# Two-layer transformer with differential and neighbourhood attention and routed experts

A Trainium2 kernel in raw Bass, and a series of changes to it. Each change is traced through the code, then its result is given.

The kernel runs two layers over a prompt group and a sample group of 128 rows each, with one instruction stream per engine and hand-placed buffers. In each layer the tensor engine computes modulation, projections, attention, the router and a shared expert, and then enters a loop of `count` visits, each covering one pair of experts and 64 slots per expert. Banks 0 to 3 of `PS` accumulate the layer's expert output, bank 4 takes gate and up products and half of the down product, bank 5 takes gathered rows, bank 6 takes slot data and the other half, and bank 7 takes the transposed `hid`. The scalar engine copies each down product into `yhi`, the vector engine puts the remainder into `ylo`, and the next `scatter` adds both to banks 0 to 3. Only semaphores order the engines, and those named in `LOOP` are separate for each layer.

## The inputs

The reference program's inputs, by name, type and shape:

~~~text
x_prompt: float32 [1, 128, 1024]
x_sample: float32 [1, 128, 1024]
cache_diff_k: float32 [1, 2, 128, 4, 128]
cache_diff_v: float32 [1, 2, 128, 4, 128]
cache_na_k: float32 [1, 2, 128, 4, 64]
cache_na_v: float32 [1, 2, 128, 4, 64]
c: float32 [1, 1024]
c_ctx: float32 [1024]
w_ada: float32 [2, 1024, 6144]
b_ada: float32 [2, 6144]
g_pre_mix: float32 [2, 1024]
g_post_mix: float32 [2, 1024]
g_pre_ffn: float32 [2, 1024]
g_post_ffn: float32 [2, 1024]
w_in: float32 [2, 1024, 2560]
w_out: float32 [2, 1024, 1024]
diff_lambda: float32 [2, 4, 64]
g_diff: float32 [2, 128]
na_bias: float32 [2, 4, 15, 31]
pool_w: float32 [2, 4, 64, 64]
pool_scale: float32 [2, 256]
w_router: float32 [2, 1024, 64]
b_router: float32 [2, 64]
w_gate: float32 [2, 64, 1024, 256]
w_up: float32 [2, 64, 1024, 256]
w_down: float32 [2, 64, 256, 1024]
ws_gate: float32 [2, 1024, 256]
ws_up: float32 [2, 1024, 256]
ws_down: float32 [2, 256, 1024]
~~~

## The kernel

This version passes the check below. Parts that the changes do not touch are left out, as marked.

~~~python
import math
from contextlib import ExitStack
import numpy as np
import concourse.bass as bass
from concourse import mybir
D = 1024
DEPTH = 2
T = 128
NG = 2
PAST = 128
P = 128
KT = D // P
DA_H, DA_QK, DA_V = 4, 64, 128
DA_W = DA_H * DA_V
NA_H, NA_DIM = 4, 64
NA_W = NA_H * NA_DIM
NA_ROWS, NA_COLS, GRID_W = 8, 16, 64
WINDOWS = (2, 4, 8, 16)
POOL_CH = 64
IN_COLS = 3 * DA_W + 3 * NA_W + len(WINDOWS) * POOL_CH
NA_AT = 3 * DA_W
POOL_AT = NA_AT + 3 * NA_W
N_EXP, F = 64, 256
FT = F // P
N_EXP_GROUPS, TOP_GROUPS = 8, 4
ROUTED_SCALE = 2.5
EPS = 1e-6
NEG = -1e30
HALF = 512
SLOTS = 64
PAIRS = N_EXP // 2
ROUNDS = NG * T // SLOTS
VISITS = PAIRS * ROUNDS
NULL = VISITS
BIG = 3e38
ADA = 6
VECS = ADA + 4
ITEM = 12288
GU, DN = 4096, 8192
WOUT_AT, TEMP_AT = 16384, 12288
SHARED_AT, SHARED_DN_AT = 12288, 16384
def const_layout():
    at, where = 0, {}
    for name, n in (("ident", P), ("cos", 64), ("sin", 32), ("band", 4 * P), ("before", 64),
                    ("slot", SLOTS), ("row", 1), ("visit", VISITS), ("earlier", P)):
        where[name] = (at, n)
        at += n
    return where, at
def program(nc, io):
    f32, f32r, bf16, i32 = mybir.dt.float32, mybir.dt.float32r, mybir.dt.bfloat16, mybir.dt.int32
    ALU, ACT, AX = mybir.AluOpType, mybir.ActivationFunctionType, mybir.AxisListType
    where, n_const = const_layout()
    base = 16512
    cursor = [base]
    def sb(name, shape, dt=f32, at=None):
        size = int(np.prod(shape[1:])) * (2 if dt == bf16 else 4)
        size = (size + 31) // 32 * 32
        start = cursor[0] if at is None else at
        if at is None:
            cursor[0] += size
        assert start + size <= 229344, (name, start + size)
        return nc.alloc_sbuf_tensor_at(name, shape, dt, offset=start)
    W = sb("weights", [P, 2 * ITEM])
# ... lines 64 to 85 left out
    U = sb("U", [P, NG, IN_COLS])
# ... lines 87 to 116 left out
    RK = sb("slot_of", [P, NG, 2 * (VISITS + 1)])
# ... lines 118 to 151 left out
    C = {k: const[:, a:a + n] for k, (a, n) in where.items()}
    ident = C["ident"]
    ctx = ExitStack()
    with ctx:
        PS = ctx.enter_context(nc.psum_tensor("PS", [P, 8, HALF], f32))
        def sem(name):
            return ctx.enter_context(nc.semaphore(name))
# ... lines 159 to 172 left out
        sd_mm, sd_max, sd_exp, comb_ready = sem("sd_mm"), sem("sd_max"), sem("sd_exp"), sem("comb_ready")
        wt_mm, wt_a, wt_d, pv_mm = sem("wt_mm"), sem("wt_a"), sem("wt_d"), sem("pv_mm")
        oa_sq, oa_ms, oa_root = sem("oa_sq"), sem("oa_ms"), sem("oa_root")
        pt_mm, pt_ready, pm_mm = sem("pt_mm"), sem("pt_ready"), sem("pm_mm")
        ns_mm, ns_max, ns_exp = sem("ns_mm"), sem("ns_max"), sem("ns_exp")
        nwt_mm, nwt_a, nwt_d, npv_mm, cat_done = sem("nwt_mm"), sem("nwt_a"), sem("nwt_d"), sem("npv_mm"), sem("cat_done")
        wo_mm, resid = sem("wo_mm"), sem("resid")
        x_hi, x_rest, x_mid, x3_ready = sem("x_hi"), sem("x_rest"), sem("x_mid"), sem("x3_ready")
        rlog_mm, s_ready, mask_ready, rank_mm = sem("rlog_mm"), sem("s_ready"), sem("mask_ready"), sem("rank_mm")
        item_ready, item_mm, table_ready = sem("item_ready"), sem("item_mm"), sem("table_ready")
        sh_mm, sh_silu, sh_hid, sht_mm, shT_ready = sem("sh_mm"), sem("sh_silu"), sem("sh_hid"), sem("sht_mm"), sem("shT_ready")
        sp_passed = sem("sp_passed")
        shd_mm, y_zero, acc_done = sem("shd_mm"), sem("y_zero"), sem("acc_done")
        LOOP = ("picked", "ga_mm", "xg_a", "xg_d", "gu_mm", "silu_done", "hid_done", "ht_mm", "hidT_done",
                "put_mm", "slots_done", "down_mm", "yhi_done", "ylo_done", "sc_mm",
                "gu_in0", "gu_in1", "dn_in0", "dn_in1")
        L = [{n: sem(f"{n}_{l}") for n in LOOP} for l in range(DEPTH)]
        block = ctx.enter_context(nc.Block())
        def rows(w):
            return w.rearrange("(p j) n -> p (j n)", p=P)
        def load_pair(sp, l, buf, expert, names=("w_gate", "w_up", "w_down")):
            at = buf * ITEM
            gu = W[:, at:at + 2 * GU].rearrange("p (e g n) -> p e g n", e=2, g=2)
            dn = W[:, at + DN:at + ITEM].rearrange("p (e n) -> p e n", e=2)
            for name in names:
                dst, done = {"w_gate": (gu[:, :, 0, :], "gu_in"), "w_up": (gu[:, :, 1, :], "gu_in"), "w_down": (dn, "dn_in")}[name]
                src = io[name][l, bass.ds(expert, 2), :, :].rearrange("e (p j) n -> p e (j n)", p=P)
                sp.dma_start(dst, src).then_inc(L[l][f"{done}{buf}"], 16)
        @block.sync
        def _(sp):
            sp.dma_start(c_in[:, 0, :], io["c_ctx"].rearrange("(p j) -> p j", p=P)).then_inc(c_loaded, 16)
            sp.dma_start(c_in[:, 1, :], io["c"][0, :].rearrange("(p j) -> p j", p=P)).then_inc(c_loaded, 16)
            for l in range(DEPTH):
                if l:
                    sp.wait_ge(acc_done, l)
                for i in range(ADA):
                    slot = i % 3
                    if i >= 3:
                        sp.wait_ge(ada_mm, ADA * l + i - 2)
                    dst = W[:, slot * 8192:(slot + 1) * 8192].rearrange("p (j n) -> p j n", j=KT)
                    src = io["w_ada"][l].rearrange("(p j) n -> p j n", p=P)[:, :, i * D:(i + 1) * D]
                    sp.dma_start(dst, src).then_inc(ada_in[slot], 16)
                    if l == 0 and i == 0:
                        sp.dma_start(const[:, :], io["const"]).then_inc(const_in, 16)
                        sp.dma_start(x[:, 0, :], io["x_prompt"][0]).then_inc(x_in, 16)
                        sp.dma_start(x[:, 1, :], io["x_sample"][0]).then_inc(x_in, 16)
                for part, need in enumerate((4, 5, 5, 6)):
                    sp.wait_ge(ada_mm, ADA * l + need)
                    a = part * 2 * IN_COLS
                    sp.dma_start(W[:, a:a + 2 * IN_COLS], rows(io["w_in"][l])[:, a:a + 2 * IN_COLS]).then_inc(win_in, 16)
                sp.wait_ge(u_mm, 10 * (l + 1))
                sp.dma_start(W[:, WOUT_AT:WOUT_AT + KT * D], rows(io["w_out"][l])).then_inc(wout_in, 16)
                load_pair(sp, l, 0, 0)
                sp.wait_ge(wo_mm, NG * (l + 1))
                for k, name in enumerate(("ws_gate", "ws_up")):
                    a = SHARED_AT + k * KT * F
                    sp.dma_start(W[:, a:a + KT * F], rows(io[name][l])).then_inc(shared_in, 16)
                sp.dma_start(W[:, SHARED_DN_AT:SHARED_DN_AT + FT * D], rows(io["ws_down"][l])).then_inc(shared_dn_in, 16)
                sp.wait_ge(shd_mm, l + 1)
                load_pair(sp, l, 1, 2)
                sp.wait_ge(table_ready, l + 1)
                count = sp.value_load(n_visits[0:1, 0:1], min_val=PAIRS, max_val=VISITS)
                with sp.Fori(2, count, 2) as i:
                    for b in range(2):
                        visit = sp.value_load(visits[0:1, bass.ds(i + b, 1)], min_val=0, max_val=NULL)
                        expert = sp.snap((visit & (PAIRS - 1)) * 2)
                        sp.wait_ge(L[l]["gu_mm"], i + (b - 1))
                        sp.sem_inc(sp_passed, 1)
                        load_pair(sp, l, b, expert, ("w_gate", "w_up"))
                        sp.wait_ge(L[l]["down_mm"], i * 2 + 2 * (b - 1))
                        sp.sem_inc(sp_passed, 1)
                        load_pair(sp, l, b, expert, ("w_down",))
            for g, name in enumerate(("y_prompt", "y_sample")):
                sp.wait_ge(resid, 2 * NG * DEPTH)
                sp.dma_start(io[name][0], x[:, g, :]).then_inc(y_out, 16)
            sp.wait_ge(y_out, 32)
            sp.wait_ge(kv_out, 64 * DEPTH)
        @block.gpsimd
        def _(pool):
            for l in range(DEPTH):
                if l:
                    pool.wait_ge(resid, 2 * NG * l)
                for q in range(4):
                    src = io["vec_rows"][l].rearrange("v (a n) -> v a n", a=2)[:, q % 2, :]
                    pool.dma_start(vecs[32 * q:32 * q + 32, :, :], src.partition_broadcast(32)).then_inc(vecs_in, 16)
                def small(dst, src):
                    pool.dma_start(dst, src).then_inc(small_in, 16)
                small(cdk[:, :], io["cache_diff_k"][0, l].rearrange("t h d -> t (h d)"))
                small(cdv[:, :], io["cache_diff_v"][0, l].rearrange("t h d -> t (h d)"))
                small(cnk[:, :], io["cache_na_k"][0, l].rearrange("t h d -> t (h d)"))
                small(cnv[:, :], io["cache_na_v"][0, l].rearrange("t h d -> t (h d)"))
                small(nab[:, :, :], io["na_bias_grid"][l])
                for par in range(2):
                    small(poolw[64 * par:64 * par + 64, :, :],
                          io["pool_w"][l].rearrange("(a b) c d -> b c a d", b=2)[par])
                small(pscale[:, :], io["pool_scale"][l].partition_broadcast(P))
                small(gd[:, :], io["g_diff"][l].partition_broadcast(P))
                small(lam4[:, :, :], io["diff_lambda"][l].partition_broadcast(P))
                for part in range(2):
                    for k in range(3):
                        if part == 0:
                            pool.wait_ge(mod_ready, ADA * l + k + 1)
                        elif k == 0:
                            pool.wait_ge(mod_ready, ADA * (l + 1))
                            pool.wait_ge(h_ready, NG * (2 * l + 1))
                        elif k == 2:
                            pool.wait_ge(resid, NG * (2 * l + 1))
                        for g in range(NG):
                            for a in range(2):
                                q = 64 * g + 32 * a
                                nc.gpsimd.partition_broadcast(mb[:, k, g, a * HALF:(a + 1) * HALF],
                                                              modv[q:q + 1, 3 * part + k, :]).then_inc(bcast, 1)
                    if part == 0:
                        pool.wait_ge(u_a, 5 * (l + 1))
                        for name, at, n in (("new_diff_k", DA_W, DA_W), ("new_diff_v", 2 * DA_W, DA_W),
                                            ("new_na_k", NA_AT + NA_W, NA_W), ("new_na_v", NA_AT + 2 * NA_W, NA_W)):
                            pool.dma_start(io[name][0, l].rearrange("t h d -> t (h d)"), U[:, 0, at:at + n]).then_inc(kv_out, 16)
                pool.wait_ge(kv_out, 64 * (l + 1))
                pool.wait_ge(wo_mm, NG * (l + 1))
                pool.wait_ge(h_ready, NG * (2 * l + 2))
                pool.dma_start(wr[:, :, :], rows(io["w_router"][l]).rearrange("p (j e) -> p j e", j=KT)).then_inc(router_in, 16)
                pool.dma_start(brt[:, :], io["b_router"][l].partition_broadcast(P)).then_inc(router_in, 16)
        @block.tensor
        def _(pe):
            mm = nc.tensor.matmul
            def transpose_rows(g, banks):
                for j in range(KT):
                    src = h[:, g, :].rearrange("t (p j) -> t j p", j=KT)[:, j, :]
                    last = nc.tensor.transpose(PS[:, banks + j // 4, (j % 4) * P:(j % 4 + 1) * P], src, ident)
                last.then_inc(tr_mm, 1)
            def hT_wait(r, g):
                pe.wait_ge(hT_a, NG * r + g + 1)
                pe.wait_ge(hT_d, NG * r + g + 1)
            def attention(l, g):
                n = NG * l + g + 1
                K = T * (1 + g)
# ... lines 309 to 312 left out
                for k in range(12):
                    if k < 8:
                        src = rot[:, k * P:(k + 1) * P] if g else U[:, 0, k * P:(k + 1) * P]
                    else:
                        src = U[:, g, NA_AT + (k - 8) * P:NA_AT + (k - 7) * P]
                    last = nc.tensor.transpose(PS[:, k // 4, (k % 4) * P:(k % 4 + 1) * P], src, ident)
                last.then_inc(qk_mm, 1)
                pe.wait_ge(qk_a, n)
                pe.wait_ge(qk_d, n)
                if g:
                    pe.wait_ge(ct_ready, l + 1)
                for hh in range(DA_H):
                    for m in range(2):
                        r0 = 64 * m
                        if g == 0:
                            last = mm(PS[:, 3 + m, hh * T:(hh + 1) * T], qkT[r0:r0 + 64, hh, :], qkT[r0:r0 + 64, 4 + hh, :], start=True, stop=True)
                        else:
                            bank, col = 3 + 2 * m + hh // 2, (hh % 2) * K
                            mm(PS[:, bank, col:col + T], qkT[r0:r0 + 64, hh, :], qkT[r0:r0 + 64, 4 + hh, :], start=True, stop=True)
                            last = mm(PS[:, bank, col + T:col + K], qkT[r0:r0 + 64, hh, :], cacheT[r0:r0 + 64, hh, :], start=True, stop=True)
                last.then_inc(sd_mm, 1)
                for w in range(4):
                    last = mm(PS[64 * (w % 2):64 * (w % 2) + 64, 7, (w // 2) * T:(w // 2 + 1) * T],
                              U[:, g, POOL_AT + w * POOL_CH:POOL_AT + (w + 1) * POOL_CH],
                              C["band"][:, w * P:(w + 1) * P], start=True, stop=True)
                last.then_inc(pt_mm, 1)
                pe.wait_ge(comb_ready, n)
# ... lines 340 to 383 left out
            for l in range(DEPTH):
                S = L[l]
                if l:
                    pe.wait_ge(resid, 2 * NG * l)
                for i in range(ADA):
                    pe.wait_ge(ada_in[i % 3], 16 * (2 * l + i // 3 + 1))
                    w = W[:, (i % 3) * 8192:(i % 3 + 1) * 8192].rearrange("p (j n) -> p j n", j=KT)
                    for j in range(KT):
                        for q in range(4):
                            last = mm(PS[32 * q:32 * q + 32, i, :], cb[:, q // 2, j, :],
                                      w[:, j, (q % 2) * HALF:(q % 2 + 1) * HALF], start=j == 0, stop=j == KT - 1,
                                      tile_position=(0, 32 * q))
                    last.then_inc(ada_mm, 1)
                pe.wait_ge(const_in, 16)
                pe.wait_ge(mod_ready, ADA * (l + 1))
                for g in range(NG):
                    pe.wait_ge(h_ready, NG * 2 * l + g + 1)
                    transpose_rows(g, 2 * g)
                hT_wait(3 * l, 1)
                pe.wait_ge(win_in, 64 * (l + 1))
                for k in range(10):
                    n, g = k // 2, k % 2
                    if k >= 8:
                        pe.wait_ge((u_a, u_d)[g], 5 * l + 1)
                    for j in range(KT):
                        last = mm(PS[:, (4 + k) % 8, :], hT[:, j, g, :],
                                  W[:, j * IN_COLS + n * HALF:j * IN_COLS + (n + 1) * HALF], start=j == 0, stop=j == KT - 1)
                    last.then_inc(u_mm, 1)
                pe.wait_ge(u_a, 5 * (l + 1))
                pe.wait_ge(u_d, 5 * (l + 1))
                pe.wait_ge(small_in, 160 * (l + 1))
                for k in range(6):
                    src = cdk[:, k * P:(k + 1) * P] if k < 4 else cnk[:, (k - 4) * P:(k - 3) * P]
                    last = nc.tensor.transpose(PS[:, 6 + k // 4, (k % 4) * P:(k % 4 + 1) * P], src, ident)
                last.then_inc(ct_mm, 1)
                pe.wait_ge(ct_ready, l + 1)
                attention(l, 0)
                attention(l, 1)
                for g in range(NG):
                    pe.wait_ge(cat_done, NG * l + g + 1)
                    transpose_rows(g, 2 * g)
                hT_wait(3 * l + 1, 1)
                pe.wait_ge(wout_in, 16 * (l + 1))
                for g in range(NG):
                    for n in range(2):
                        for j in range(KT):
                            last = mm(PS[:, 4 + 2 * g + n, :], hT[:, j, g, :],
                                      W[:, WOUT_AT + j * D + n * HALF:WOUT_AT + j * D + (n + 1) * HALF],
                                      start=j == 0, stop=j == KT - 1)
                    last.then_inc(wo_mm, 1)
                for g in range(NG):
                    pe.wait_ge(h_ready, NG * (2 * l + 1) + g + 1)
                    transpose_rows(g, 2 * g)
                hT_wait(3 * l + 2, 1)
                pe.wait_ge(router_in, 32 * (l + 1))
                for g in range(NG):
                    for j in range(KT):
                        last = mm(PS[:, 7, g * N_EXP:(g + 1) * N_EXP], hT[:, j, g, :], wr[:, j, :], start=j == 0, stop=j == KT - 1)
                last.then_inc(rlog_mm, 1)
                pe.wait_ge(shared_in, 32 * (l + 1))
                wsg = W[:, SHARED_AT:SHARED_AT + 2 * KT * F].rearrange("p (g j n) -> p g j n", g=2, j=KT)
                for g in range(NG):
# ... lines 446 to 459 left out
                mm(PS[:, 7, 256:320], ones[:, :], maskb[:, 0, :], start=True, stop=False)
                mm(PS[:, 7, 256:320], ones[:, :], maskb[:, 1, :], start=False, stop=True).then_inc(rank_mm, 1)
                pe.wait_ge(shT_ready, l + 1)
                pe.wait_ge(shared_dn_in, 16 * (l + 1))
                for g in range(NG):
                    for n in range(2):
                        for j in range(FT):
                            last = mm(PS[:, 2 * g + n, :], shT[:, g, j, :],
                                      W[:, SHARED_DN_AT + j * D + n * HALF:SHARED_DN_AT + j * D + (n + 1) * HALF],
                                      start=j == 0, stop=j == FT - 1, skip_group_check=True)
                last.then_inc(shd_mm, 1)
                pe.wait_ge(item_ready, l + 1)
                mm(PS[0:1, 7, 320:448], item[:, 0:1], ident, start=True, stop=True).then_inc(item_mm, 1)
                def gather(u, half):
                    for j in range(4):
                        jj = 4 * half + j
                        for g in range(NG):
                            for part in range(3):
                                last = mm(PS[:, 5, j * P:(j + 1) * P], x3[:, g, part, jj, :], pick[:, u % 2, g, 0:P],
                                          start=(g, part) == (0, 0), stop=(g, part) == (1, 2), skip_group_check=True)
                    last.then_inc(S["ga_mm"], 1)
                def scatter_prep(u):
                    for g in range(NG):
                        nc.tensor.transpose(PS[:, 6, 64 * g:64 * (g + 1)].bitcast(bf16), pick[:, u % 2, g, 0:P], ident16[:, :])
                    for g in range(NG):
                        last = mm(PS[:, 6, 128:134], pick[:, u % 2, g, 0:P], pick[:, u % 2, g, P:P + 6],
                                  start=g == 0, stop=g == NG - 1, skip_group_check=True)
                    last.then_inc(S["put_mm"], 1)
                def scatter(u):
                    for g in range(NG):
                        for part, y in enumerate((yhi, ylo)):
                            for n in range(2):
                                last = mm(PS[:, 2 * g + n, :], put[:, u % 2, g * T:(g + 1) * T], y[:, n * HALF:(n + 1) * HALF],
                                          start=False, stop=False, skip_group_check=True)
                    last.then_inc(S["sc_mm"], 1)
                def gate_up(b, js):
                    w = W[:, b * ITEM:b * ITEM + 2 * GU].rearrange("p (e g j n) -> p e g j n", e=2, g=2, j=KT)
                    for j in js:
                        for e in range(2):
                            last = mm(PS[64 * e:64 * e + 64, 4, :].rearrange("p (a n) -> p a n", a=2),
                                      xgT[:, b, j, 64 * e:64 * e + 64], w[:, e, :, j, :],
                                      start=j == 0, stop=j == KT - 1, skip_group_check=True)
                    return last
                pe.wait_ge(x3_ready, NG * (l + 1))
                pe.wait_ge(table_ready, l + 1)
                count = pe.value_load(n_visits[0:1, 0:1], min_val=PAIRS, max_val=VISITS)
                pe.wait_ge(S["picked"], 1)
                gather(0, 0)
                scatter_prep(0)
                pe.wait_ge(S["xg_a"], 1)
                gather(0, 1)
                pe.wait_ge(S["picked"], 2)
                pe.wait_ge(S["xg_d"], 1)
                gather(1, 0)
                pe.wait_ge(y_zero, 3 * (l + 1))
                with pe.Fori(0, count, 2) as i:
                    for b in range(2):
                        pe.wait_ge(S[f"gu_in{b}"], i * 16 + 32)
                        pe.wait_ge(S["xg_a"], i + (b + 1))
                        pe.wait_ge(S["xg_d"], i + (b + 1))
                        pe.wait_ge(S["ylo_done"], i * 2 + 2 * b)
                        gate_up(b, range(4))
                        pe.wait_ge(S["xg_a"], i + (b + 2))
                        gather(b + 1, 1)
                        gate_up(b, range(4, KT)).then_inc(S["gu_mm"], 1)
                        pe.wait_ge(S["slots_done"], i + (b + 1))
                        scatter(b + 1)
                        scatter_prep(b + 1)
                        pe.wait_ge(S["hid_done"], i + (b + 1))
                        for j in range(FT):
                            src = hid[:, :].rearrange("t (p j) -> t j p", j=FT)[:, j, :]
                            last = nc.tensor.transpose(PS[:, 7, j * P:(j + 1) * P], src, ident)
                        last.then_inc(S["ht_mm"], 1)
                        pe.wait_ge(S["hidT_done"], i + (b + 1))
                        pe.wait_ge(S["slots_done"], i + (b + 2))
                        pe.wait_ge(S[f"dn_in{b}"], i * 8 + 16)
                        w = W[:, b * ITEM + DN:(b + 1) * ITEM].rearrange("p (e j n) -> p e j n", e=2, j=FT)
                        for n, bank in enumerate((6, 4)):
                            for j in range(FT):
                                for e in range(2):
                                    last = mm(PS[64 * e:64 * e + 64, bank, :], hidT[:, j, 64 * e:64 * e + 64],
                                              w[:, e, j, n * HALF:(n + 1) * HALF], start=j == 0, stop=j == FT - 1,
                                              skip_group_check=True)
                            last.then_inc(S["down_mm"], 1)
                        pe.wait_ge(S["picked"], i + (b + 3))
                        pe.wait_ge(S["xg_d"], i + (b + 2))
                        gather(b, 0)
                pe.wait_ge(S["ylo_done"], count * 2)
                scatter(1)
                pe.wait_ge(S["sc_mm"], count + 1)
                mm(PS[0:1, 7, 0:1], ident[:, 0:1], ident[:, 0:1], start=True, stop=True).then_inc(acc_done, 1)
        @block.scalar
        def _(act):
            run = nc.scalar.activation
            def rows_out(r):
                for g in range(NG):
                    act.wait_ge(tr_mm, NG * r + g + 1)
                    run(hT[:, 0:4, g, :], PS[:, 2 * g, :].rearrange("p (j t) -> p j t", j=4), ACT.Copy).then_inc(hT_a, 1)
            def norm_squares(q, src):
                for g in range(NG):
                    run(h[:, g, :], src(g), ACT.Square, accum_out=ss[:, g:g + 1]).then_inc(squares, 1)
                act.wait_ge(ms_ready, q + 1)
                run(rstd[:, 0:NG], rstd[:, 0:NG], ACT.Sqrt).then_inc(root_ready, 1)
            def attention(l, g):
                n = NG * l + g + 1
                K, nb = T * (1 + g), 1 + g
                act.wait_ge(qk_mm, n)
                run(qkT[:, 0:4, :], PS[:, 0, :].rearrange("p (k t) -> p k t", k=4), ACT.Copy)
                run(qkT[:, 8:12, :], PS[:, 2, :].rearrange("p (k t) -> p k t", k=4), ACT.Copy).then_inc(qk_a, 1)
                act.wait_ge(pt_mm, n)
                run(pooledT, PS[:, 7, 0:256].rearrange("p (w t) -> p w t", w=2), ACT.Copy).then_inc(pt_ready, 1)
                act.wait_ge(sd_max, n)
                for k in range(8):
                    src = PS[:, 3 + k // 4, (k % 4) * K:(k % 4 + 1) * K] if g == 0 else PS[:, 3 + k // 2, (k % 2) * K:(k % 2 + 1) * K]
                    last = run(probs[:, k, 0:K], src, ACT.Exp, bias=nm[:, k:k + 1], scale=DA_QK ** -0.5, accum_out=rs[:, k:k + 1])
                last.then_inc(sd_exp, 1)
                act.wait_ge(wt_mm, n)
                run(wT[:, 0:4, :], PS[:, 0, :].rearrange("p (k t) -> p k t", k=4), ACT.Copy).then_inc(wt_a, 1)
                act.wait_ge(pv_mm, n)
                run(sq, PS[:, 2, :], ACT.Square).then_inc(oa_sq, 1)
                act.wait_ge(ns_max, n)
                for k in range(NA_H):
                    src = PS[:, 5 + k // 2, (k % 2) * K:(k % 2 + 1) * K] if g == 0 else sall[:, k, :]
                    last = run(probs[:, k, 0:K], src, ACT.Exp, bias=nm[:, k:k + 1],
                               scale=NA_DIM ** -0.5 if g == 0 else 1.0, accum_out=rs[:, k:k + 1])
                last.then_inc(ns_exp, 1)
                act.wait_ge(nwt_mm, n)
                run(wT[:, 0:4, :], PS[:, 3, :].rearrange("p (k t) -> p k t", k=4), ACT.Copy).then_inc(nwt_a, 1)
                act.wait_ge(oa_ms, n)
                run(rstd[:, 4:8], rstd[:, 4:8], ACT.Sqrt).then_inc(oa_root, 1)
            act.wait_ge(c_loaded, 32)
            run(silu_c[:, :, :], c_in[:, :, :], ACT.Silu).then_inc(c_silu, 1)
            for l in range(DEPTH):
                S = L[l]
                if l == 0:
                    act.wait_ge(x_in, 32)
                else:
                    act.wait_ge(resid, 2 * NG * l)
                norm_squares(4 * l, lambda g: x[:, g, :])
                rows_out(3 * l)
                act.wait_ge(lam_e_in, l + 1)
                run(nlam[:, 2:4], nlam[:, 2:4], ACT.Exp).then_inc(lam_e, 1)
                for n in range(5):
                    act.wait_ge(u_mm, 10 * l + 2 * n + 1)
                    run(U[:, 0, n * HALF:(n + 1) * HALF], PS[:, (4 + 2 * n) % 8, :], ACT.Copy).then_inc(u_a, 1)
                act.wait_ge(ct_mm, l + 1)
                run(cacheT[:, 0:4, :], PS[:, 6, :].rearrange("p (k t) -> p k t", k=4), ACT.Copy)
                run(cacheT[:, 4:6, :], PS[:, 7, 0:256].rearrange("p (k t) -> p k t", k=2), ACT.Copy).then_inc(ct_ready, 1)
                attention(l, 0)
                attention(l, 1)
                rows_out(3 * l + 1)
                act.wait_ge(wo_mm, NG * (l + 1))
                norm_squares(4 * l + 1, lambda g: PS[:, 4 + 2 * g:6 + 2 * g, :].rearrange("p a n -> p (a n)"))
                act.wait_ge(resid, NG * (2 * l + 1))
                norm_squares(4 * l + 2, lambda g: x[:, g, :])
                rows_out(3 * l + 2)
                act.wait_ge(rlog_mm, l + 1)
                run(s_[:, :, :], PS[:, 7, 0:NG * N_EXP].rearrange("p (g e) -> p g e", g=NG), ACT.Sigmoid).then_inc(s_ready, 1)
                act.wait_ge(kv_out, 64 * (l + 1))
                for g in range(NG):
                    run(x3[:, g, 0, :, :], h[:, g, :].rearrange("t (p j) -> t j p", j=KT), ACT.Copy).then_inc(x_hi, 1)
                for g in range(NG):
                    act.wait_ge(sh_mm, NG * l + g + 1)
# ... lines 623 to 628 left out
                def gathered(b, half):
                    return xgT[:, b, 4 * half:4 * half + 4, :], PS[:, 5, :].rearrange("p (j s) -> p j s", j=4)
                act.wait_ge(table_ready, l + 1)
                count = act.value_load(n_visits[0:1, 0:1], min_val=PAIRS, max_val=VISITS)
                act.wait_ge(S["ga_mm"], 1)
# ... lines 634 to 636 left out
                with act.Fori(0, count, 2) as i:
                    for b in range(2):
# ... lines 639 to 642 left out
                        for n, bank in enumerate((6, 4)):
                            act.wait_ge(S["down_mm"], i * 2 + (2 * b + n + 1))
                            run(yhi[:, n * HALF:(n + 1) * HALF], PS[:, bank, :], ACT.Copy).then_inc(S["yhi_done"], 1)
                        act.wait_ge(S["ga_mm"], i * 2 + (2 * b + 5))
                        run(*gathered(b, 0), ACT.Copy).then_inc(S["xg_a"], 1)
                act.wait_ge(acc_done, l + 1)
                norm_squares(4 * l + 3, lambda g: PS[:, 2 * g:2 * g + 2, :].rearrange("p a n -> p (a n)"))
        @block.vector
        def _(dve):
            v = nc.vector
            steps = [0]
            def step(ins):
                ins.then_inc(dve_step, 1)
                steps[0] += 1
            def settled():
                dve.wait_ge(dve_step, steps[0])
            def rows_out(r):
                for g in range(NG):
                    dve.wait_ge(tr_mm, NG * r + g + 1)
                    v.tensor_copy(hT[:, 4:8, g, :], PS[:, 2 * g + 1, :].rearrange("p (j t) -> p j t", j=4)).then_inc(hT_d, 1)
            def norm_scale(q):
                dve.wait_ge(squares, NG * (q + 1))
                v.tensor_scalar(rstd[:, 0:NG], ss[:, 0:NG], 1.0 / D, EPS, ALU.mult, ALU.add).then_inc(ms_ready, 1)
                dve.wait_ge(root_ready, q + 1)
                step(v.reciprocal(rstd[:, 0:NG], rstd[:, 0:NG]))
                settled()
            def pre_norm(q, bcasts):
                norm_scale(q)
                dve.wait_ge(bcast, bcasts)
                for g in range(NG):
                    step(v.scalar_tensor_tensor(h[:, g, :], x[:, g, :], rstd[:, g:g + 1], mb[:, 1, g, :], ALU.mult, ALU.mult))
                for g in range(NG):
                    settled()
                    v.tensor_tensor(h[:, g, :], h[:, g, :], mb[:, 0, g, :], ALU.add).then_inc(h_ready, 1)
            def post_norm(q, src, bcasts):
                norm_scale(q)
                dve.wait_ge(bcast, bcasts)
                for g in range(NG):
                    step(v.scalar_tensor_tensor(h[:, g, :], src(g), rstd[:, g:g + 1], mb[:, 2, g, :], ALU.mult, ALU.mult))
                for g in range(NG):
                    settled()
                    v.tensor_tensor(x[:, g, :], x[:, g, :], h[:, g, :], ALU.add).then_inc(resid, 1)
            def attention(l, g):
                n = NG * l + g + 1
                K, nb = T * (1 + g), 1 + g
                cat = h[:, g, :]
                dve.wait_ge(qk_mm, n)
                v.tensor_copy(qkT[:, 4:8, :], PS[:, 1, :].rearrange("p (k t) -> p k t", k=4)).then_inc(qk_d, 1)
                dve.wait_ge(sd_mm, n)
                step(v.tensor_reduce(mx[:, :], PS[:, 3:5 + 2 * g, :].rearrange("p a (k c) -> p (a k) c", c=K), AX.X, ALU.max))
                settled()
                v.tensor_scalar(nm[:, :], mx[:, :], -DA_QK ** -0.5, None, ALU.mult).then_inc(sd_max, 1)
                dve.wait_ge(sd_exp, n)
                step(v.reciprocal(rr[:, :], rs[:, :]))
# ... lines 697 to 711 left out
                if g == 0:
                    src = PS[:, 5:7, 0:2 * K].rearrange("p a (k c) -> p a k c", c=K)
                    step(v.tensor_reduce(mx[:, 0:4].rearrange("p (a k) -> p a k", a=2), src, AX.X, ALU.max))
                    settled()
                    v.tensor_scalar(nm[:, 0:4], mx[:, 0:4], -NA_DIM ** -0.5, None, ALU.mult).then_inc(ns_max, 1)
                else:
                    src = PS[:, 5:7, :].rearrange("p a (k c) -> p (a k) c", c=K)
# ... lines 719 to 722 left out
                    settled()
                    v.tensor_scalar(nm[:, 0:4], mx[:, 0:4], -1.0, None, ALU.mult).then_inc(ns_max, 1)
                dve.wait_ge(oa_sq, n)
                step(v.tensor_reduce(ss[:, 4:8], sq.rearrange("p (h d) -> p h d", h=DA_H), AX.X, ALU.add))
                settled()
                v.tensor_scalar(rstd[:, 4:8], ss[:, 4:8], 1.0 / DA_V, EPS, ALU.mult, ALU.add).then_inc(oa_ms, 1)
                dve.wait_ge(pm_mm, n)
                by = "p (wh par c) -> p par wh c"
# ... lines 731 to 753 left out
            v.tensor_copy(earlier[:, :], C["earlier"]).then_inc(consts16, 1)
            v.tensor_copy(ident16[:, :], ident).then_inc(consts16, 1)
            v.memset(ones[:, :], 1.0).then_inc(consts16, 1)
            for l in range(DEPTH):
                S = L[l]
                dve.wait_ge(vecs_in, 64 * (l + 1))
                for i in range(ADA):
                    dve.wait_ge(ada_mm, ADA * l + i + 1)
                    gain = vecs[:, ADA + {1: 0, 2: 1, 4: 2, 5: 3}.get(i, 0), :]
                    if i % 3 == 0:
                        v.tensor_tensor(modv[:, i, :], PS[:, i, :], vecs[:, i, :], ALU.add).then_inc(mod_ready, 1)
                    else:
                        step(v.tensor_tensor(modv[:, i, :], PS[:, i, :], vecs[:, i, :], ALU.add))
                        settled()
                        v.scalar_tensor_tensor(modv[:, i, :], modv[:, i, :], float(i % 3 == 1), gain, ALU.add, ALU.mult).then_inc(mod_ready, 1)
                pre_norm(4 * l, 24 * l + 8)
                rows_out(3 * l)
# ... lines 771 to 774 left out
                settled()
                v.tensor_reduce(nlam[:, 2:4], pairs[:, :, 0, :], AX.X, ALU.add).then_inc(lam_e_in, 1)
                dve.wait_ge(lam_e, l + 1)
                step(v.tensor_tensor(nlam[:, 1:2], nlam[:, 3:4], nlam[:, 2:3], ALU.subtract))
# ... lines 779 to 781 left out
                for n in range(5):
                    dve.wait_ge(u_mm, 10 * l + 2 * n + 2)
                    v.tensor_copy(U[:, 1, n * HALF:(n + 1) * HALF], PS[:, (5 + 2 * n) % 8, :]).then_inc(u_d, 1)
                dve.wait_ge(u_d, 5 * l + 2)
                qk = U[:, 1, 0:2 * DA_W]
# ... lines 787 to 797 left out
                v.tensor_tensor(rot5[:, :, :, 0, :], rot5[:, :, :, 0, :], tmp5[:, :, :, 0, :], ALU.subtract)
                v.tensor_tensor(rot5[:, :, :, 1, :], rot5[:, :, :, 1, :], tmp5[:, :, :, 1, :], ALU.add).then_inc(rope_done, 1)
                dve.wait_ge(rope_done, l + 1)
                attention(l, 0)
# ... lines 802 to 891 left out
                settled()
                v.tensor_tensor(item[:, 0:1], item[:, 1:2], item[:, 2:3], ALU.add).then_inc(item_ready, 1)
                step(v.tensor_scalar(n_visits[0:1, 0:1], incl[0:1, VISITS - 1:VISITS], 1.0, None, ALU.add))
                settled()
                step(v.tensor_scalar(n_visits[0:1, 0:1], n_visits[0:1, 0:1], 1, 1, ALU.logical_shift_right, ALU.logical_shift_left))
                step(v.memset(visits[0:1, VISITS:], NULL))
                dve.wait_ge(item_mm, l + 1)
                step(v.tensor_copy(visits[0:1, 0:VISITS], PS[0:1, 7, 320:448]))
                dve.wait_ge(shd_mm, l + 1)
                settled()
                v.memset(yhi[:, :].bitcast(f32), 0.0).then_inc(y_zero, 1)
                v.memset(ylo[:, :].bitcast(f32), 0.0).then_inc(y_zero, 1)
                v.memset(put[:, 1, :].bitcast(f32), 0.0).then_inc(y_zero, 1)
                v.memset(slot_gate[:, :], 0.0).then_inc(table_ready, 1)
                dve.wait_ge(table_ready, l + 1)
                dve.wait_ge(y_zero, 3 * (l + 1))
                def choose(u, visit):
                    slots = RK[:, :, bass.ds(visit * 2, 2)].unsqueeze(3).to_broadcast([P, NG, 2, SLOTS])
                    iota = C["slot"].unsqueeze(1).unsqueeze(1).to_broadcast([P, NG, 2, SLOTS])
                    v.tensor_tensor(pick[:, u % 2, :, 0:P].rearrange("p g (e s) -> p g e s", e=2), iota, slots, ALU.is_equal)
                    pair = visit & (PAIRS - 1)
                    v.tensor_copy(pick[:, u % 2, :, P:P + 6],
                                  G3[:, :, :, :].rearrange("p g e k -> p g (e k)")[:, :, bass.ds(pair * 6, 6)]).then_inc(S["picked"], 1)
                def slots_of(u):
                    v.tensor_copy(put[:, u % 2, :].rearrange("p (g t) -> p g t", g=NG),
                                  PS[:, 6, 0:128].rearrange("p (g t) -> p g t", g=NG).bitcast(bf16))
                    for e in range(2):
                        last = v.tensor_reduce(slot_gate[64 * e:64 * e + 64, u % 2:u % 2 + 1],
                                               PS[64 * e:64 * e + 64, 6, 128 + 3 * e:131 + 3 * e], AX.X, ALU.add)
                    last.then_inc(S["slots_done"], 1)
                count = dve.value_load(n_visits[0:1, 0:1], min_val=PAIRS, max_val=VISITS)
                choose(0, 0)
                choose(1, 1)
                dve.wait_ge(S["put_mm"], 1)
                slots_of(0)
                dve.wait_ge(S["ga_mm"], 2)
                v.tensor_copy(xgT[:, 0, 4:8, :], PS[:, 5, :].rearrange("p (j s) -> p j s", j=4)).then_inc(S["xg_d"], 1)
                with dve.Fori(0, count, 2) as i:
                    for b in range(2):
                        visit = dve.value_load(visits[0:1, bass.ds(i + (b + 2), 1)], min_val=0, max_val=NULL)
                        dve.wait_ge(S["ga_mm"], i * 2 + (2 * b + 4))
                        v.tensor_copy(xgT[:, 1 - b, 4:8, :], PS[:, 5, :].rearrange("p (j s) -> p j s", j=4)).then_inc(S["xg_d"], 1)
                        dve.wait_ge(S["silu_done"], i + (b + 1))
                        dve.wait_ge(S["slots_done"], i + (b + 1))
                        v.scalar_tensor_tensor(hid[:, :], PS[:, 4, F:2 * F], slot_gate[:, b:b + 1], silu[:, :], ALU.mult, ALU.mult)\
                            .then_inc(S["hid_done"], 1)
# ... lines 938 to 940 left out
                        for n, bank in enumerate((6, 4)):
                            dve.wait_ge(S["yhi_done"], i * 2 + (2 * b + n + 1))
                            cols = slice(n * HALF, (n + 1) * HALF)
                            v.tensor_tensor(ylo[:, cols], PS[:, bank, :], yhi[:, cols].bitcast(f32), ALU.subtract).then_inc(S["ylo_done"], 1)
                post_norm(4 * l + 3, lambda g: PS[:, 2 * g:2 * g + 2, :].rearrange("p a n -> p (a n)"), 24 * (l + 1))
OUTPUTS = (("y_prompt", (1, T, D)), ("y_sample", (1, T, D)), ("new_diff_k", (1, DEPTH, T, DA_H, 2 * DA_QK)),
           ("new_diff_v", (1, DEPTH, T, DA_H, DA_V)), ("new_na_k", (1, DEPTH, T, NA_H, NA_DIM)),
           ("new_na_v", (1, DEPTH, T, NA_H, NA_DIM)))
PASSED = ("x_prompt", "x_sample", "cache_diff_k", "cache_diff_v", "cache_na_k", "cache_na_v", "c", "c_ctx", "w_ada",
          "w_in", "w_out", "diff_lambda", "g_diff", "pool_w", "pool_scale", "w_router", "b_router",
          "w_gate", "w_up", "w_down", "ws_gate", "ws_up", "ws_down")
def constants():
    where, n = const_layout()
    out = np.zeros((P, n), np.float32)
    def put(name, a):
        at, m = where[name]
        out[:, at:at + m] = np.asarray(a, np.float32).reshape(P, m)
# ... lines 958 to 986 left out
def kernel(**inputs):
# ... lines 988 to 996 left out
    io = {k: nc.dram_tensor(f"in_{k}", v.shape, mybir.dt.from_np(v.dtype), kind="ExternalInput").ap() for k, v in arrays.items()}
    for name, shape in OUTPUTS:
        io[name] = nc.dram_tensor(f"out_{name}", shape, mybir.dt.float32, kind="ExternalOutput").ap()
# ... lines 1000 to 1003 left out
~~~

## The check

Each version is built for the chip and then run in the instruction-level simulator with its race detector on. The run must end, and the outputs must be finite and agree with the reference within bounds. A version can fail by a data race (a PSUM bank conflict among them), a semaphore race, a deadlock, NaN or inf, wrong values, a read of memory that it has not written, or a refusal by the build. The simulator fills memory that was never written with NaN and refuses most reads of bytes that still belong to an earlier tile.

## Change 1, to the kernel above

~~~diff
--- before.py
+++ after.py
@@ -295,7 +295,7 @@
         @block.tensor
         def _(pe):
             mm = nc.tensor.matmul
-            def transpose_rows(g, banks):
+            def transpose_rows(g, banks, r, ready):
                 for j in range(KT):
                     src = h[:, g, :].rearrange("t (p j) -> t j p", j=KT)[:, j, :]
                     last = nc.tensor.transpose(PS[:, banks + j // 4, (j % 4) * P:(j % 4 + 1) * P], src, ident)
@@ -324,8 +324,9 @@
                 for hh in range(DA_H):
                     for m in range(2):
                         r0 = 64 * m
+                        out = PS[:, 3 + m, hh * T:(hh + 1) * T] if g == 0 else None
                         if g == 0:
-                            last = mm(PS[:, 3 + m, hh * T:(hh + 1) * T], qkT[r0:r0 + 64, hh, :], qkT[r0:r0 + 64, 4 + hh, :], start=True, stop=True)
+                            last = mm(out, qkT[r0:r0 + 64, hh, :], qkT[r0:r0 + 64, 4 + hh, :], start=True, stop=True)
                         else:
                             bank, col = 3 + 2 * m + hh // 2, (hh % 2) * K
                             mm(PS[:, bank, col:col + T], qkT[r0:r0 + 64, hh, :], qkT[r0:r0 + 64, 4 + hh, :], start=True, stop=True)
@@ -398,7 +399,7 @@
                 pe.wait_ge(mod_ready, ADA * (l + 1))
                 for g in range(NG):
                     pe.wait_ge(h_ready, NG * 2 * l + g + 1)
-                    transpose_rows(g, 2 * g)
+                    transpose_rows(g, 2 * g, 3 * l, None)
                 hT_wait(3 * l, 1)
                 pe.wait_ge(win_in, 64 * (l + 1))
                 for k in range(10):
@@ -421,7 +422,9 @@
                 attention(l, 1)
                 for g in range(NG):
                     pe.wait_ge(cat_done, NG * l + g + 1)
-                    transpose_rows(g, 2 * g)
+                    if g == 1:
+                        pass
+                    transpose_rows(g, 2 * g, 3 * l + 1, None)
                 hT_wait(3 * l + 1, 1)
                 pe.wait_ge(wout_in, 16 * (l + 1))
                 for g in range(NG):
@@ -433,7 +436,7 @@
                     last.then_inc(wo_mm, 1)
                 for g in range(NG):
                     pe.wait_ge(h_ready, NG * (2 * l + 1) + g + 1)
-                    transpose_rows(g, 2 * g)
+                    transpose_rows(g, 2 * g, 3 * l + 2, None)
                 hT_wait(3 * l + 2, 1)
                 pe.wait_ge(router_in, 32 * (l + 1))
                 for g in range(NG):
@@ -544,7 +547,7 @@
                         pe.wait_ge(S["picked"], i + (b + 3))
                         pe.wait_ge(S["xg_d"], i + (b + 2))
                         gather(b, 0)
-                pe.wait_ge(S["ylo_done"], count * 2)
+                pe.wait_ge(S["ylo_done"], count * 2 + 2)
                 scatter(1)
                 pe.wait_ge(S["sc_mm"], count + 1)
                 mm(PS[0:1, 7, 0:1], ident[:, 0:1], ident[:, 0:1], start=True, stop=True).then_inc(acc_done, 1)
@@ -610,7 +613,8 @@
                 rows_out(3 * l + 1)
                 act.wait_ge(wo_mm, NG * (l + 1))
                 norm_squares(4 * l + 1, lambda g: PS[:, 4 + 2 * g:6 + 2 * g, :].rearrange("p a n -> p (a n)"))
-                act.wait_ge(resid, NG * (2 * l + 1))
+                for g in range(NG):
+                    act.wait_ge(resid, NG * (2 * l + 1))
                 norm_squares(4 * l + 2, lambda g: x[:, g, :])
                 rows_out(3 * l + 2)
                 act.wait_ge(rlog_mm, l + 1)
~~~

The change gives `transpose_rows` two unused parameters, names one matmul destination `out`, repeats the scalar engine's `resid` wait, and raises the tensor engine's last `ylo_done` wait to `count * 2 + 2`. Two things are to be checked: whether `ylo_done` reaches `count * 2 + 2` in every layer, and whether the repeated `resid` wait holds `norm_squares` back exactly as far as the single one did.

The two subtractions into `ylo` that close a vector visit each carry `.then_inc(S["ylo_done"], 1)`, so a visit adds 2. `dve.Fori(0, count, 2)` with two values of `b` makes `count` visits, and `S = L[l]` gives each layer its own semaphore. The in-loop wait `i * 2 + 2 * b` counts on the same scale, 2 per earlier visit. With `count` at its minimum of 32, `ylo_done` ends at 64 while the tensor engine asks for 66.

The repeated wait asks for `NG * (2 * l + 1)` both times, 2 in layer 0. Increments only raise `resid`, so the second wait passes with the first, and `norm_squares` is held exactly as far.

The circle closes in layer 0. The tensor engine stops before `scatter(1)`, so `acc_done` stays 0. The scalar engine waits for `acc_done` 1 before its fourth `norm_squares`, so `squares` stays at 6. The vector engine, out of its loop, waits in `norm_scale` for 8 and raises `ylo_done` no further.

Verdict: it deadlocks.

Result: the version deadlocked.

~~~text
DeadlockException: Deadlock detected!
simulate(): machine quiescent with 35 timeline(s) still parked — deadlock:
  core 0 I-1386: parked on DeviceAcquire { device: Engine { engine: PE, component: WAIT_STAGE }, role: OTHER, parts: DeviceParts { mask: 65535, mode: 0 } }
  core 0 I-1386: parked on SemWait { wait: SyncWait { sync_type: semaphore, id: 200, ant_name: Some("ylo_done_0"), wait_mode: sem_ge_reg, wait_value: None, wait_reg: Some("PE_tmp_1383") }, receive_overhead_ns: 29 }
  core 0 I-1387: parked on DeviceAcquire { device: Engine { engine: PE, component: WAIT_STAGE }, role: OTHER, parts: DeviceParts { mask: 65535, mode: 0 } }
  core 0 I-1388: parked on DeviceAcquire { device: Engine { engine: PE, component: WAIT_STAGE }, role: OTHER, parts: DeviceParts { mask: 65535, mode: 0 } }
[cut]
~~~

## Change 2, to the kernel above

~~~diff
--- before.py
+++ after.py
@@ -182,7 +182,7 @@
         item_ready, item_mm, table_ready = sem("item_ready"), sem("item_mm"), sem("table_ready")
         sh_mm, sh_silu, sh_hid, sht_mm, shT_ready = sem("sh_mm"), sem("sh_silu"), sem("sh_hid"), sem("sht_mm"), sem("shT_ready")
         sp_passed = sem("sp_passed")
-        shd_mm, y_zero, acc_done = sem("shd_mm"), sem("y_zero"), sem("acc_done")
+        shd_mm, acc_done = sem("shd_mm"), sem("acc_done")
         LOOP = ("picked", "ga_mm", "xg_a", "xg_d", "gu_mm", "silu_done", "hid_done", "ht_mm", "hidT_done",
                 "put_mm", "slots_done", "down_mm", "yhi_done", "ylo_done", "sc_mm",
                 "gu_in0", "gu_in1", "dn_in0", "dn_in1")
@@ -511,7 +511,6 @@
                 pe.wait_ge(S["picked"], 2)
                 pe.wait_ge(S["xg_d"], 1)
                 gather(1, 0)
-                pe.wait_ge(y_zero, 3 * (l + 1))
                 with pe.Fori(0, count, 2) as i:
                     for b in range(2):
                         pe.wait_ge(S[f"gu_in{b}"], i * 16 + 32)
@@ -544,7 +543,7 @@
                         pe.wait_ge(S["picked"], i + (b + 3))
                         pe.wait_ge(S["xg_d"], i + (b + 2))
                         gather(b, 0)
-                pe.wait_ge(S["ylo_done"], count * 2)
+                pe.wait_ge(S["ylo_done"], count * 2 + 2)
                 scatter(1)
                 pe.wait_ge(S["sc_mm"], count + 1)
                 mm(PS[0:1, 7, 0:1], ident[:, 0:1], ident[:, 0:1], start=True, stop=True).then_inc(acc_done, 1)
@@ -899,12 +898,13 @@
                 step(v.tensor_copy(visits[0:1, 0:VISITS], PS[0:1, 7, 320:448]))
                 dve.wait_ge(shd_mm, l + 1)
                 settled()
-                v.memset(yhi[:, :].bitcast(f32), 0.0).then_inc(y_zero, 1)
-                v.memset(ylo[:, :].bitcast(f32), 0.0).then_inc(y_zero, 1)
-                v.memset(put[:, 1, :].bitcast(f32), 0.0).then_inc(y_zero, 1)
-                v.memset(slot_gate[:, :], 0.0).then_inc(table_ready, 1)
-                dve.wait_ge(table_ready, l + 1)
-                dve.wait_ge(y_zero, 3 * (l + 1))
+                step(v.memset(yhi[:, :].bitcast(f32), 0.0))
+                step(v.memset(put[:, 1, :].bitcast(f32), 0.0))
+                step(v.memset(slot_gate[:, :], 0.0))
+                settled()
+                for n in range(2):
+                    v.memset(ylo[:, n * HALF:(n + 1) * HALF].bitcast(f32), 0.0).then_inc(S["ylo_done"], 1)
+                v.sem_inc(table_ready, 1)
                 def choose(u, visit):
                     slots = RK[:, :, bass.ds(visit * 2, 2)].unsqueeze(3).to_broadcast([P, NG, 2, SLOTS])
                     iota = C["slot"].unsqueeze(1).unsqueeze(1).to_broadcast([P, NG, 2, SLOTS])
~~~

The change removes `y_zero`, counts the zeroing of `ylo` as two `ylo_done` increments, raises only the wait after the loop by two, and signals `table_ready` with `sem_inc`. Two things are to be checked: whether the zeros in `yhi`, `ylo` and `put` land before the first `scatter`, and whether the in-loop `ylo_done` wait keeps `gate_up` off bank 4 until the previous visit's `ylo` subtraction has read it.

The memsets of `yhi`, `put[:, 1, :]` and `slot_gate` are steps, and `settled()` waits for them. The two `ylo` memsets come next, then `choose(0, 0)` and `choose(1, 1)`, four more vector instructions. The `picked` increments of both calls sit on vector instructions behind the `ylo` memsets. The tensor engine waits for `picked` 2 ahead of the loop, so the zeros precede the first `scatter`.

The memsets leave `ylo_done` at 2 before any visit. Visit 0's second down product goes to bank 4; the scalar engine copies it after `down_mm` 2, and the vector engine subtracts after `yhi_done` 2. For visit 1 the tensor engine asks `xg_a` and `xg_d` for 2, counts already demanded inside visit 0, and `ylo_done` for `i * 2 + 2 * b`, again 2, which the memsets alone supply.

So visit 1's `gate_up(b, range(4))` writes bank 4 with nothing ordering it behind the scalar copy. The `scatter` after it reads `ylo` equally unordered, but stands later in the tensor engine's program.

Verdict: it fails with a data race.

Result: the version failed with a data race.

~~~text
PsumBankConflict: PSUM bank conflict (core 0): PE WRITE(PS) and the earlier Activation READ(PS) both use PSUM bank 4, partitions 0-31, and nothing orders them: the earlier instruction is Activation instruction #76 and engine PE is only synchronized with Activation instructions through #74. Two engines may not access one 2048-byte PSUM bank within the same 32-partition quadrant at the same time, reads included and whether or not their bytes overlap (here partitions 0-127 on Activation and 0-63 on PE): the bank is one single-ported RAM per partition and the hardware does not arbitrate. On trn2 the NEFF runs to completion and NRT reports TRAINIUM_NC_ERROR_TYPE_PSUM_COLLISION (NRT_EXEC_COMPLETED_WITH_ERR, code 1004), a colliding read can return corrupted data and a colliding Activation or DVE write is mostly dropped; measured for every pairing of a PE write, an Activation read or write and a DVE read or write in one block, clean across quadrants and across banks. Order the two with a semaphore wait, or put them on different banks. (neuron-cc's scheduler fences such pairs, in a pass concourse does not run; Tile serializes the accesses to each PSUM bank.)
[cut]
~~~

## Change 3, to the kernel above

~~~diff
--- before.py
+++ after.py
@@ -511,7 +511,6 @@
                 pe.wait_ge(S["picked"], 2)
                 pe.wait_ge(S["xg_d"], 1)
                 gather(1, 0)
-                pe.wait_ge(y_zero, 3 * (l + 1))
                 with pe.Fori(0, count, 2) as i:
                     for b in range(2):
                         pe.wait_ge(S[f"gu_in{b}"], i * 16 + 32)
~~~

The change deletes the tensor engine's wait on `y_zero` before the expert loop and leaves the vector engine's memsets and its own `y_zero` wait in place. Two things are to be checked: whether the vector engine's `y_zero` wait precedes every `picked` increment that the tensor engine waits for, and whether the zeros in `yhi`, `ylo` and `put` are ordered before the first `scatter` reads them.

The memsets of `yhi`, `ylo` and `put[:, 1, :]` each carry `.then_inc(y_zero, 1)`, 3 per layer. `dve.wait_ge(y_zero, 3 * (l + 1))` follows them, asking for 3 in layer 0 and 6 in layer 1. Below that line stand `choose(0, 0)` and `choose(1, 1)`, whose copies raise `S["picked"]`, a semaphore of its own for each layer. The Trainium skill's PSUM page says that an update attached to an engine instruction fires on its completion. A first `picked` therefore exists only once all three memsets have finished.

The tensor engine waits for `picked` 1 before `gather(0, 0)` and for 2 before `gather(1, 0)`. Its first `scatter(b + 1)`, with `i` and `b` at 0, comes behind both and reads `put[:, 1, :]`, `yhi` and `ylo`. The scalar engine overwrites `yhi` only after `down_mm` 1, which the tensor engine raises after that scatter, and the vector engine overwrites `ylo` only after `yhi_done`. The first scatter therefore reads finished zeros and adds nothing to banks 0 to 3.

Verdict: it passes the check.

Result: the version passed the check.

## Change 4, on top of change 3

~~~diff
--- before.py
+++ after.py
@@ -182,7 +182,7 @@
         item_ready, item_mm, table_ready = sem("item_ready"), sem("item_mm"), sem("table_ready")
         sh_mm, sh_silu, sh_hid, sht_mm, shT_ready = sem("sh_mm"), sem("sh_silu"), sem("sh_hid"), sem("sht_mm"), sem("shT_ready")
         sp_passed = sem("sp_passed")
-        shd_mm, y_zero, acc_done = sem("shd_mm"), sem("y_zero"), sem("acc_done")
+        shd_mm, acc_done = sem("shd_mm"), sem("acc_done")
         LOOP = ("picked", "ga_mm", "xg_a", "xg_d", "gu_mm", "silu_done", "hid_done", "ht_mm", "hidT_done",
                 "put_mm", "slots_done", "down_mm", "yhi_done", "ylo_done", "sc_mm",
                 "gu_in0", "gu_in1", "dn_in0", "dn_in1")
@@ -516,7 +516,7 @@
                         pe.wait_ge(S[f"gu_in{b}"], i * 16 + 32)
                         pe.wait_ge(S["xg_a"], i + (b + 1))
                         pe.wait_ge(S["xg_d"], i + (b + 1))
-                        pe.wait_ge(S["ylo_done"], i * 2 + 2 * b)
+                        pe.wait_ge(S["ylo_done"], i * 2 + (2 * b + 2))
                         gate_up(b, range(4))
                         pe.wait_ge(S["xg_a"], i + (b + 2))
                         gather(b + 1, 1)
@@ -543,7 +543,7 @@
                         pe.wait_ge(S["picked"], i + (b + 3))
                         pe.wait_ge(S["xg_d"], i + (b + 2))
                         gather(b, 0)
-                pe.wait_ge(S["ylo_done"], count * 2)
+                pe.wait_ge(S["ylo_done"], count * 2 + 2)
                 scatter(1)
                 pe.wait_ge(S["sc_mm"], count + 1)
                 mm(PS[0:1, 7, 0:1], ident[:, 0:1], ident[:, 0:1], start=True, stop=True).then_inc(acc_done, 1)
@@ -898,12 +898,13 @@
                 step(v.tensor_copy(visits[0:1, 0:VISITS], PS[0:1, 7, 320:448]))
                 dve.wait_ge(shd_mm, l + 1)
                 settled()
-                v.memset(yhi[:, :].bitcast(f32), 0.0).then_inc(y_zero, 1)
-                v.memset(ylo[:, :].bitcast(f32), 0.0).then_inc(y_zero, 1)
-                v.memset(put[:, 1, :].bitcast(f32), 0.0).then_inc(y_zero, 1)
-                v.memset(slot_gate[:, :], 0.0).then_inc(table_ready, 1)
-                dve.wait_ge(table_ready, l + 1)
-                dve.wait_ge(y_zero, 3 * (l + 1))
+                step(v.memset(yhi[:, :].bitcast(f32), 0.0))
+                step(v.memset(put[:, 1, :].bitcast(f32), 0.0))
+                step(v.memset(slot_gate[:, :], 0.0))
+                settled()
+                for n in range(2):
+                    v.memset(ylo[:, n * HALF:(n + 1) * HALF].bitcast(f32), 0.0).then_inc(S["ylo_done"], 1)
+                v.sem_inc(table_ready, 1)
                 def choose(u, visit):
                     slots = RK[:, :, bass.ds(visit * 2, 2)].unsqueeze(3).to_broadcast([P, NG, 2, SLOTS])
                     iota = C["slot"].unsqueeze(1).unsqueeze(1).to_broadcast([P, NG, 2, SLOTS])
~~~

The change removes `y_zero`, counts the zeroing of `ylo` as two `ylo_done` increments, raises both tensor-engine waits on `ylo_done` by two, and signals `table_ready` with `sem_inc`. Two things are to be checked: whether each `ylo_done` threshold matches the increments made before that visit, and whether the values that `table_ready` and `picked` announce, with the zeroed `yhi` and `put`, are complete when they are signalled.

Each layer's `ylo_done` starts at 0. The two half-width `ylo` memsets add 2, and each visit's two subtractions add 2 more. Before visit `i + b` the total is `i * 2 + (2 * b + 2)`, exactly the in-loop threshold: 2 for visit 0, 4 for visit 1. Visit 1's `gate_up` thus enters bank 4 only after visit 0's subtractions have read banks 6 and 4, and those waited for the scalar copies through `yhi_done`. After `count` visits the total is `count * 2 + 2`, as the last wait asks. The memsets need nothing from the loop, so visit 0 can start.

`n_visits` and `visits` are written under `step`, and the `settled()` behind `dve.wait_ge(shd_mm, l + 1)` waits for them. The memsets of `yhi`, `put` and `slot_gate` are steps too, and a second `settled()` precedes both `v.sem_inc(table_ready, 1)` and `choose`. So `table_ready` and `picked` follow finished writes. The `ylo` memsets, which `table_ready` does not cover, are held by `ylo_done` 2 ahead of visit 0's `scatter`.

Verdict: it passes the check.

Result: the version passed the check.

## Change 5, on top of change 3

~~~diff
--- before.py
+++ after.py
@@ -543,7 +543,7 @@
                         pe.wait_ge(S["picked"], i + (b + 3))
                         pe.wait_ge(S["xg_d"], i + (b + 2))
                         gather(b, 0)
-                pe.wait_ge(S["ylo_done"], count * 2)
+                pe.wait_ge(S["ylo_done"], count * 2 + 2)
                 scatter(1)
                 pe.wait_ge(S["sc_mm"], count + 1)
                 mm(PS[0:1, 7, 0:1], ident[:, 0:1], ident[:, 0:1], start=True, stop=True).then_inc(acc_done, 1)
~~~

The change raises the tensor engine's `ylo_done` wait after the expert loop from `count * 2` to `count * 2 + 2` and alters nothing else. Two things are to be checked: whether the vector engine's increments bring `ylo_done` to `count * 2 + 2` in each layer, and whether the last `scatter(1)` reads `yhi` and `ylo` only after the last visit has written them.

The vector engine raises `S["ylo_done"]` in the two subtractions that close a visit, for `n` 0 and 1. Its loop makes `count` visits, so a layer's semaphore goes from 0 to `count * 2`. The zeroing memsets of the version it starts from count in `y_zero` instead. `count` is even and lies between 32 and 128; at 32 the semaphore ends at 64 and the wait asks for 66.

The increment that brings it to `count * 2` is the last visit's second subtraction, which waited for `yhi_done` of the same half. At that count `yhi` and `ylo` already hold what `scatter(1)` needs, so the two extra counts add no order.

They only hold the tensor engine, in layer 0 already. The matmul that raises `acc_done` stands behind the wait. The scalar engine asks for `acc_done` 1 before its fourth `norm_squares`, so `squares` stays at 6. The vector engine waits for 8 in `norm_scale` and has left the loop that raises `ylo_done`. The sync engine stops at `sp.wait_ge(acc_done, l)` for layer 1.

Verdict: it deadlocks.

Result: the version deadlocked.

~~~text
DeadlockException: Deadlock detected!
simulate(): machine quiescent with 35 timeline(s) still parked — deadlock:
  core 0 I-1385: parked on DeviceAcquire { device: Engine { engine: PE, component: WAIT_STAGE }, role: OTHER, parts: DeviceParts { mask: 65535, mode: 0 } }
  core 0 I-1385: parked on SemWait { wait: SyncWait { sync_type: semaphore, id: 200, ant_name: Some("ylo_done_0"), wait_mode: sem_ge_reg, wait_value: None, wait_reg: Some("PE_tmp_1382") }, receive_overhead_ns: 29 }
  core 0 I-1386: parked on DeviceAcquire { device: Engine { engine: PE, component: WAIT_STAGE }, role: OTHER, parts: DeviceParts { mask: 65535, mode: 0 } }
  core 0 I-1387: parked on DeviceAcquire { device: Engine { engine: PE, component: WAIT_STAGE }, role: OTHER, parts: DeviceParts { mask: 65535, mode: 0 } }
[cut]
~~~
